# A change to a kernel

A Trainium2 kernel in raw Bass. Each change is traced through the code before it is run; then its result is given, and at the end why.

## The inputs

From the reference program:

~~~python
D_MODEL = 1024
BATCH = 1
SEQ = 256
DEPTH = 2
CHUNK = 64
WINDOW = 128
WINDOW_CHUNKS = WINDOW // CHUNK
EPS = 1e-6
NEG_INF = -1e30
N_Q_HEADS = 8
N_KV_HEADS = 2
HEAD_DIM = 64
ATTN_WIDTH = N_Q_HEADS * HEAD_DIM
KV_WIDTH = N_KV_HEADS * HEAD_DIM
GLA_HEADS = 4
GLA_WIDTH = D_MODEL - ATTN_WIDTH
GLA_HEAD_V = GLA_WIDTH // GLA_HEADS
GLA_KEY_WIDTH = GLA_WIDTH // 2
GLA_HEAD_K = GLA_KEY_WIDTH // GLA_HEADS
GATE_RANK = 16
GATE_TAU = 16.0
D_FF = 2816
IN_COLS = ATTN_WIDTH + 2 * KV_WIDTH + 2 * GLA_KEY_WIDTH + GLA_WIDTH + GATE_RANK + GLA_WIDTH
kernel_name = "hymba_swa_sink_gla_macaron"
_drawn_inputs = setup_inputs
def setup_inputs(seed: int = 0) -> dict:
    key = jax.random.key(seed)
    ks = jax.random.split(key, 24)
    nrm = lambda k, shape, scale: jax.random.normal(k, shape, jnp.float32) * scale
    gain = lambda k, shape: 1.0 + 0.02 * jax.random.normal(k, shape, jnp.float32)
    L, D, F = DEPTH, D_MODEL, D_FF
    return {
        "x": jax.random.normal(ks[0], (BATCH, SEQ, D), jnp.float32),
        "ffn1_norm": gain(ks[1], (L, D)),
        "ffn1_w_gate": nrm(ks[2], (L, D, F), D ** -0.5),
        "ffn1_w_up": nrm(ks[3], (L, D, F), D ** -0.5),
        "ffn1_w_down": nrm(ks[4], (L, F, D), F ** -0.5),
        "mix_norm": gain(ks[5], (L, D)),
        "w_in": nrm(ks[6], (L, D, IN_COLS), D ** -0.5),
        "attn_sinks": nrm(ks[7], (L, N_Q_HEADS), 0.5),
        "attn_out_norm": gain(ks[8], (L, ATTN_WIDTH)),
        "gla_gate_up": nrm(ks[9], (L, GATE_RANK, GLA_KEY_WIDTH), GATE_RANK ** -0.5),
        "gla_gate_bias": nrm(ks[10], (L, GLA_KEY_WIDTH), 0.1),
        "gla_out_norm": gain(ks[11], (L, GLA_HEAD_V)),
        "w_out": nrm(ks[12], (L, D, D), D ** -0.5),
        "ffn2_norm": gain(ks[13], (L, D)),
        "ffn2_w_gate": nrm(ks[14], (L, D, F), D ** -0.5),
        "ffn2_w_up": nrm(ks[15], (L, D, F), D ** -0.5),
        "ffn2_w_down": nrm(ks[16], (L, F, D), F ** -0.5),
        "final_norm": gain(ks[17], (D,)),
    }
def setup_inputs(seed=0):
    import zlib
    import numpy as np
    out = dict(_drawn_inputs(seed))
    spreads = {}
    factors = {'ffn1_norm': 3.634,
     'attn_out_norm': 13.384,
     'gla_gate_bias': 2.728,
     'gla_out_norm': 20.429,
     'ffn2_norm': 6.114,
     'final_norm': 8.248,
     'attn_sinks': 4.845}
    for name, (base, spread) in spreads.items():
        noise = np.random.default_rng([zlib.crc32(name.encode()), seed]).standard_normal(out[name].shape)
        drawn = base * np.exp(spread * noise) if base else spread * noise
        out[name] = __import__('jax').numpy.asarray(drawn.astype(out[name].dtype))
    for name, factor in factors.items():
        out[name] = (out[name] * factor).astype(out[name].dtype)
    return out
~~~

## The kernel

This version passes the check below. Parts that the changes do not touch are left out, as marked.

~~~python
from contextlib import ExitStack
import concourse.bass as bass
from concourse import mybir
F32 = mybir.dt.float32
F32R = mybir.dt.float32r
I32 = mybir.dt.int32
ALU = mybir.AluOpType
ACT = mybir.ActivationFunctionType
AX = mybir.AxisListType
P = 128
SEQ = 256
D = 1024
DEPTH = 2
KT = D // P
TT = SEQ // P
FF = 2816
UC = 256
GROUPS = FF // UC
FT = UC // P
CHUNK = 64
NCH = SEQ // CHUNK
HEADS = 8
HD = 64
GH = 4
DK = 64
RANK = 16
TAU = 16.0
EPS = 1e-6
SLOT = KT * UC
WIDE = UC + RANK
C_Q, C_K = 0, 512
C_QG, C_KG, C_VG, C_RG = 768, 1024, 1280, 1808
G_MIX, G_FFN2, G_NEXT = 0, KT, 2 * KT
G_ATT = 3 * KT
G_BIAS = G_ATT + 4
G_GLA = G_BIAS + 2
G_SINK = G_GLA + 1
G_UP = G_SINK + HEADS
NPAR = G_UP + 256
SEEN = 320
K_DIST, K_MASK, K_ID = 0, SEEN, SEEN + P
NCST = K_ID + P
FU = 3 * GROUPS
MU = 15
LU = 2 * FU + MU
FFN_TURN = (0, (FU + MU) // 3)
MIX_TURN = FU // 3
TURNS = LU // 3
FIRST = [(0,), (1,), (2, 3), (4, 5), (6, 7)]
LAST = len(FIRST) - 1
QUEUED = 2
WO_K = [(0,), (1,), (2, 3), (4,), (5,), (6, 7)]
WIDTH = [SLOT, KT * WIDE] + [SLOT] * 7 + [D * len(ks) for ks in WO_K]
(M_KV, M_V1, M_Q0, M_Q1, M_QG, M_KG, M_V0, M_R0, M_R1, M_WO) = range(10)
PAIRED = [M_Q0, M_Q1, M_WO, M_WO + 1, M_WO + 2]
STEP = 32
STACK = 3 * STEP
BLOCKS = ((1, 64, 192), (0, 256, 128))
ST = 1
WARM = 11
SETS = 6
KEEP = 10
ENDS = [(0, 2), (2, 4), (4, 5), (5, 6), (6, 8)]
RS = 8
MAGIC = float(0x5F3759DF)
def head(s):
    return s // 2 + 4 * (s % 2)
def trunk(nc, xt, par_d, gain0_d, cst_d, fg, fu, fd, w_in, w_out, out):
    ctx = ExitStack()
    with ctx:
        def sb(name, shape, dt=F32):
            return ctx.enter_context(nc.sbuf_tensor(name, shape, dt))
        def sem(name):
            return ctx.enter_context(nc.semaphore(name))
# ... lines 75 to 123 left out
        S = sb("S", [P, HEADS, 3 * P])
        PT = sb("PT", [P, HEADS, 3 * P])
# ... lines 126 to 128 left out
        L = sb("L", [P, HEADS, 2])
# ... lines 130 to 132 left out
        AT = sb("AT", [P, 8, P])
# ... lines 134 to 139 left out
        def o_tile(tt, h):
            return ps[1 + h % 2][:, tt * UC + h // 2 * P:tt * UC + (h // 2 + 1) * P]
# ... lines 142 to 144 left out
        ps = [ctx.enter_context(nc.psum_tensor(f"ps{i}", [P, 512], F32)) for i in range(8)]
        acc = [ps[4 + i][:, :].rearrange("p (m t) -> p m t", m=2) for i in range(4)]
        def tiles(bank):
            return ps[bank][:, :].rearrange("p (m t) -> p m t", m=2)
        def split_views(slot, width, halves):
            r, h, lo = raw[:, slot, 0:width], whi[:, slot, 0:width], wlo[:, slot, 0:width]
            if halves:
                r = r.rearrange("p (h n c) -> p h n c", h=2, c=HD)
                h, lo = (w.rearrange("p (n h c) -> p h n c", h=2, c=HD) for w in (h, lo))
            return r, h, lo
        ident = cst[:, K_ID:K_ID + P]
        dist = cst[:, K_DIST:K_DIST + SEEN]
        mask = cst[:, K_MASK:K_MASK + P].bitcast(I32)
# ... lines 158 to 186 left out
        ss_done = sem("ss_done")
        rs_step = sem("rs_step")
# ... lines 189 to 195 left out
        s_up, up_step = sem("up_loaded"), sem("up_step")
        vt_ps, va_ev, logit_ps = sem("vt_ps"), sem("va_ev"), sem("logit_ps")
        z_ev, gate_act, lg_done, la_done, b_done, bd_done = (
            sem(n) for n in ("z_ev", "gate_act", "lg_done", "la_done", "b_done", "bd_done"))
        eb_done, enb_done, eend_done = sem("eb_done"), sem("enb_done"), sem("eend_done")
        qg_ev, qe_done, kg_ev, ke_done, kend_done = (
            sem(n) for n in ("qg_ev", "qe_done", "kg_ev", "ke_done", "kend_done"))
        sc_ps, S_ev, max_done, soft_step, nm_done, ds_done = (
            sem(n) for n in ("sc_ps", "S_ev", "max_done", "soft_step", "nm_done", "ds_done"))
        exp_done, es_done, inv_step, pn_done = (
            sem(n) for n in ("exp_done", "es_done", "inv_step", "pn_done"))
        ket_ps, ket_ev, pt_ps, pt_ev, pv_ps, at_ev = (
            sem(n) for n in ("ket_ps", "ket_ev", "pt_ps", "pt_ev", "pv_ps", "at_ev"))
        v_ev, A_ps, A_ev, upd_ps, st_done = (sem(n) for n in ("v_ev", "A_ps", "A_ev", "upd_ps", "st_done"))
        sg_done, o_ps, og_done, og_ps = (sem(n) for n in ("sg_done", "o_ps", "og_done", "og_ps"))
        asq_done, asum_done, ass_done, rA_ps = (
            sem(n) for n in ("asq_done", "asum_done", "ass_done", "rA_ps"))
        osq_done = sem("osq_done")
        am_done, mhi_done, mlo_done = sem("am_done"), sem("mhi_done"), sem("mlo_done")
        scaled_done = sem("scaled_done")
        s_fin = [sem(f"fin{p}") for p in range(len(ENDS))]
        s_out = sem("stored")
        block = ctx.enter_context(nc.Block())
        def first_piece(q, u, ks, signal):
            w, c = ((fg[0], 0), (fu[0], 0), (fg[0], UC), (fu[0], UC))[u]
            q.dma_start(raw[:, u % 3, ks[0] * UC:(ks[-1] + 1) * UC].rearrange("p (k c) -> p k c", k=len(ks)),
                        w[0, ks[0] * P:(ks[-1] + 1) * P, c:c + UC].rearrange("(k p) c -> p k c", p=P)
                        ).then_inc(signal, 16)
        @block.sync
        def _(sp):
            def load(slot, turn, src, width, shape):
                sp.wait_ge(lo_done, 3 * turn + slot - 2)
                sp.sem_inc(waits_met, 1)
                dst = raw[:, slot, 0:width]
                if shape:
                    dst = dst.rearrange(*shape[0], **shape[1])
                sp.dma_start(dst, src).then_inc(loaded[slot], 16)
            by_k = (("p (k c) -> p k c",), dict(k=KT))
            by_f = (("p (k c) -> p k c",), dict(k=FT))
            def up_unit(w, l, g):
                return w[bass.ds(l, 1), :, bass.ds(g * UC, UC)].rearrange("a (k p) c -> p (a k) c", p=P)
            def down_unit(w, l, g):
                return w[bass.ds(l, 1), bass.ds(g * UC, UC), :].rearrange("a (k p) c -> p (a k) c", p=P)
            def group0(f, l, turn):
                load(0, turn, up_unit(fg[f], l, 0), SLOT, by_k)
                load(1, turn, up_unit(fu[f], l, 0), SLOT, by_k)
            def group(f, l, g, turn):
                load(2, turn + g - 1, up_unit(fg[f], l, g), SLOT, by_k)
                load(0, turn + g, up_unit(fu[f], l, g), SLOT, by_k)
                load(1, turn + g, down_unit(fd[f], l, g - 1), SLOT, by_f)
            sp.dma_start(gain0[:, :], gain0_d).then_inc(s_gain0, 16)
            for p, ks in enumerate(FIRST):
                sp.dma_start(resid[:, ks[0]:ks[-1] + 1, :], xt[:, ks[0]:ks[-1] + 1, :]).then_inc(s_x[p], 16)
                for u in range(3):
                    if u or p >= QUEUED:
                        first_piece(sp, u, ks, s_piece[u][p])
            sp.dma_start(cst[:, :], cst_d).then_inc(s_cst, 16)
            for p in range(KT // 2):
                if p + 1 < LAST:
                    sp.wait_ge(lo_piece, 3 * (p + 1) + 1)
                else:
                    sp.wait_ge(lo_done, 1)
                sp.sem_inc(waits_met, 1)
                first_piece(sp, 3, (2 * p, 2 * p + 1), s_fourth[p])
            for l in range(DEPTH):
                t0 = l * TURNS
                if l:
                    load(0, t0 + 1, up_unit(fu[0], l, 1), SLOT, by_k)
                load(1, t0 + 1, down_unit(fd[0], l, 0), SLOT, by_f)
                sp.wait_ge(xlo_done, KT * (3 * l + 1))
                sp.sem_inc(waits_met, 1)
                sp.dma_start(par[:, :], par_d[bass.ds(l, 1), :, :].rearrange("a p n -> p (a n)")).then_inc(s_par, 16)
                if l:
                    sp.wait_ge(up_step, 2 * l)
                else:
                    sp.wait_ge(s_set, SETS)
                sp.sem_inc(waits_met, 1)
                for n in range(3):
                    sp.dma_start(up32[n * STEP:n * STEP + RANK, :], par_d[bass.ds(l, 1), 0:RANK, G_UP:G_UP + 256].rearrange(
                        "a p n -> p (a n)")).then_inc(s_up, 16)
                with sp.Fori(2, GROUPS) as g:
                    group(0, l, g, t0)
                load(2, t0 + GROUPS - 1, down_unit(fd[0], l, GROUPS - 1), SLOT, by_f)
                tm = t0 + MIX_TURN
                wi = w_in[bass.ds(l, 1), :, :].rearrange("a (k p) c -> p (a k) c", p=P)
                cols = {M_KV: C_K, M_V1: C_VG + UC, M_QG: C_QG, M_KG: C_KG, M_V0: C_VG,
                        M_R0: C_RG, M_R1: C_RG + UC}
                for i in range(MU):
                    if i in cols:
                        n = WIDTH[i] // KT
                        src, shape = wi[:, :, cols[i]:cols[i] + n], by_k
                    elif i in PAIRED:
                        if i in (M_Q0, M_Q1):
                            c = C_Q + (i - M_Q0) * P
                            dst = raw[:, i % 3, 0:SLOT].rearrange("p (h k c) -> p h k c", h=2, k=KT)
                            halves = [(dst[:, h], wi[:, :, c + h * 4 * HD:c + h * 4 * HD + P]) for h in range(2)]
                        else:
                            ks = WO_K[i - M_WO]
                            wo = w_out[bass.ds(l, 1), 0:512, :].rearrange("a (h j p) c -> h p (a j) c", h=2, p=HD)
                            halves = [(raw[HD * h:HD * h + HD, i % 3, 0:WIDTH[i]].rearrange(
                                "p (k c) -> p k c", k=len(ks)), wo[h, :, ks[0]:ks[-1] + 1, :]) for h in range(2)]
                        sp.wait_ge(lo_done, 3 * (tm + i // 3) + i % 3 - 2)
                        sp.sem_inc(waits_met, 1)
                        sp.dma_start(*halves[0]).then_inc(half_loaded[i % 3], 16)
                        sp.dma_start(*halves[1]).then_inc(loaded[i % 3], 16)
                        continue
                    else:
                        ks = WO_K[i - M_WO]
                        shape = (("p (k c) -> p k c",), dict(k=len(ks)))
                        src = w_out[bass.ds(l, 1), ks[0] * P:(ks[-1] + 1) * P, :].rearrange(
                            "a (k p) c -> p (a k) c", p=P)
                    load(i % 3, tm + i // 3, src, WIDTH[i], shape)
                t1 = t0 + FFN_TURN[1]
                group0(1, l, t1)
                with sp.Fori(1, GROUPS) as g:
                    group(1, l, g, t1)
                load(2, t1 + GROUPS - 1, down_unit(fd[1], l, GROUPS - 1), SLOT, by_f)
                if l < DEPTH - 1:
                    group0(0, l + 1, t0 + TURNS)
                    load(2, t0 + TURNS, up_unit(fg[0], l + 1, 1), SLOT, by_k)
            for n in (0, 1, 3):
                a, b = ENDS[n]
                sp.wait_ge(s_fin[n], 1)
                sp.dma_start(out[:, a:b, :], sq[:, a:b, :]).then_inc(s_out, 16)
            sp.wait_ge(s_out, 16 * len(ENDS))
        @block.tensor
        def _(pe):
            def three(o, w_hi, w_lo, x_hi, x_lo, start, stop):
                pe.matmul(o, w_hi, x_hi, start=start, stop=False, skip_group_check=True)
                pe.matmul(o, w_hi, x_lo, start=False, stop=False, skip_group_check=True)
                return pe.matmul(o, w_lo, x_hi, start=False, stop=stop, skip_group_check=True)
            def split_ready(slot, turn):
                pe.wait_ge(lo_done, 3 * turn + slot + 1)
            def weights(slot, k, per, a, n):
                return (whi[:, slot, k * per + a:k * per + a + n], wlo[:, slot, k * per + a:k * per + a + n])
            def sum_of(m, alone):
                return tiles(2)[:, 0, :] if alone and m == KT - 1 else acc[m // 2][:, m % 2, :]
            def up_tile(o, slot, ft):
                for k in range(KT):
                    w_hi, w_lo = weights(slot, k, UC, ft * P, P)
                    last = three(o, w_hi, w_lo, xhi[:, k, :], xlo[:, k, :], k == 0, k == KT - 1)
                return last
            def up(slot, turn, bank):
                split_ready(slot, turn)
                for ft in range(FT):
                    last = up_tile(tiles(bank)[:, ft, :], slot, ft)
                last.then_inc(unit_done, 1)
            def down(slot, turn, hb, first, alone=False, halves=False):
                if halves:
                    pe.wait_ge(half_split, 1)
                else:
                    split_ready(slot, turn)
                for ft in range(FT):
                    if halves and ft:
                        split_ready(slot, turn)
                    for m in range(KT):
                        w_hi, w_lo = weights(slot, ft, D, m * P, P)
                        last = three(sum_of(m, alone), w_hi, w_lo, hhi[hb][:, ft, :], hlo[hb][:, ft, :],
                                     first and ft == 0 and (m % 2 == 0 or (alone and m == KT - 1)), False)
                last.then_inc(unit_done, 1)
            def finish(slot, turn, per_k, x_hi, x_lo):
                split_ready(slot, turn)
                for m in range(KT):
                    for n, (h, lo) in enumerate(zip(x_hi, x_lo)):
                        w_hi, w_lo = weights(slot, n, per_k, m * P, P)
                        last = three(sum_of(m, False), w_hi, w_lo, h, lo, False, n == len(x_hi) - 1)
                    if m == KT - 1:
                        last.then_inc(unit_done, 1)
                    elif m % 2:
                        last.then_inc(acc_pair, 1)
            def finish_two(turn, grp):
                def add(m, slot, ft, stop=False):
                    w_hi, w_lo = weights(slot, ft, D, m * P, P)
                    return three(sum_of(m, True), w_hi, w_lo, hhi[slot - 1][:, ft, :], hlo[slot - 1][:, ft, :], False, stop)
                split_ready(1, turn)
                for m in range(KT):
                    add(m, 1, 0)
                for ms in ((0, 1), (2, 3), (4, 5), (6,), (7,)):
                    for m in ms:
                        last = add(m, 1, 1)
                    if ms[0] == 0:
                        pe.wait_ge(hlo_done, grp + GROUPS)
                        split_ready(2, turn)
                    elif ms[0] == KT - 1:
                        last.then_inc(unit_done, 1)
                    for m in ms:
                        add(m, 2, 0)
                        last = add(m, 2, 1, stop=True)
                    last.then_inc(unit_done if ms[0] == KT - 1 else acc_pair, 1)
            def square_sums(v):
                pe.wait_ge(sqsum_done, v + 1)
                for t in range(TT):
                    last = pe.matmul(ps[3][:, t:t + 1], sqsum[:, t * P:(t + 1) * P], ones[:, 0:1],
                                     start=True, stop=True, skip_group_check=True)
                last.then_inc(ss_done, 1)
            def spread(o, call, y, n):
                pe.wait_ge(rs_step, RS * (call + 1))
                for i in range(n):
                    last = pe.transpose(o[i // 4][:, i % 4 * P:(i % 4 + 1) * P], y[:, i:i + 1].to_broadcast([P, P]), ident)
                return last
            def half_rows(bank, a=0):
                pe.transpose(ps[bank][:, a:a + HD], ident[0:HD, :], ident[0:HD, 0:HD])
            def spread_r(call, y):
                spread([ps[3][:, 256:512]], call, y, TT).then_inc(rb_ps, 1)
            def up_pairs(bank, slot, v):
                for p in range(KT // 2):
                    for ft in range(FT):
                        for k in (2 * p, 2 * p + 1):
                            if ft == 0:
                                pe.wait_ge(xlo_done, KT * v + k + 1)
                            w_hi, w_lo = weights(slot, k, UC, ft * P, P)
                            last = three(tiles(bank)[:, ft, :], w_hi, w_lo, xhi[:, k, :], xlo[:, k, :],
                                         k == 0 and ft == 0, k == KT - 1)
                last.then_inc(unit_done, 1)
            def piece_hi(u, p, bank):
                if p < LAST:
                    pe.wait_ge(hi_piece, 3 * p + u + 1)
                else:
                    pe.wait_ge(hi_done, u + 1)
                for k in FIRST[p]:
                    for ft in range(FT):
                        pe.matmul(tiles(bank)[:, ft, :], weights(u, k, UC, ft * P, P)[0], xhi[:, k, :],
                                  start=k == 0 and ft == 0, stop=False, skip_group_check=True)
            def piece_lo(u, p, bank):
                for k in FIRST[p]:
                    pe.wait_ge(xlo_done, k + 1)
                    for ft in range(FT):
                        pe.matmul(tiles(bank)[:, ft, :], weights(u, k, UC, ft * P, P)[0], xlo[:, k, :],
                                  start=False, stop=False, skip_group_check=True)
                if p < LAST:
                    pe.wait_ge(lo_piece, 3 * p + u + 1)
                else:
                    split_ready(u, 0)
                for k in FIRST[p]:
                    for ft in range(FT):
                        last = pe.matmul(tiles(bank)[:, ft, :], weights(u, k, UC, ft * P, P)[1], xhi[:, k, :],
                                         start=False, stop=k == KT - 1, skip_group_check=True)
                if p == LAST:
                    last.then_inc(unit_done, 1)
                elif u == 0:
                    last.then_inc(first_free, 1)
            def first_units():
                for p in range(len(FIRST)):
                    piece_hi(0, p, 2)
                    if p < 2:
                        piece_hi(1, p, 7)
                    piece_lo(0, p, 2)
                    if p == LAST:
                        square_sums(0)
                    if p >= 2:
                        piece_hi(1, p, 7)
                    piece_hi(2, p, 0)
                    piece_lo(1, p, 7)
                    if p == LAST:
                        pe.wait_ge(s_cst, 16)
                        spread_r(0, rs_y)
                        half_rows(5)
                    piece_lo(2, p, 0)
                for p in range(KT // 2):
                    if p < KT // 2 - 1:
                        pe.wait_ge(lo_piece, 3 * LAST + p + 1)
                    else:
                        split_ready(0, 1)
                    for ft in range(FT):
                        for k in (2 * p, 2 * p + 1):
                            w_hi, w_lo = weights(0, k, UC, ft * P, P)
                            last = three(tiles(1)[:, ft, :], w_hi, w_lo, xhi[:, k, :], xlo[:, k, :],
                                         k == 0 and ft == 0, k == KT - 1)
                last.then_inc(unit_done, 1)
            def begin_ffn(v, t):
                split_ready(0, t)
                up_pairs(2, 0, v)
                split_ready(1, t)
                pe.wait_ge(resid_up, 4 * (v + 1))
                up_tile(tiles(7)[:, 0, :], 1, 0)
                square_sums(v)
                up_tile(tiles(7)[:, 1, :], 1, 1).then_inc(unit_done, 1)
            def ffn(f, l):
                t = l * TURNS + FFN_TURN[f]
                v = 3 * l + 2 * f
                grp = (2 * l + f) * GROUPS
                if l == 0 and f == 0:
                    first_units()
                else:
                    split_ready(2, t)
                    up_tile(tiles(0)[:, 0, :], 2, 0)
                    spread_r(5 * l + 4 * f, rs_y)
                    half_rows(1)
                    up_tile(tiles(0)[:, 1, :], 2, 1).then_inc(unit_done, 1)
                    up(0, t + 1, 1)
                pe.wait_ge(hlo_done, grp + 1)
                if f:
                    pe.wait_ge(resid_up, 4 * (3 * l + 3))
                else:
                    pe.wait_ge(resid_up, 4 * (3 * l + 1))
                alone = f == 1 and l == DEPTH - 1
                down(1, t + 1, 0, True, alone, l == 0 and f == 0)
                with pe.Fori(2, GROUPS - alone) as g:
                    pe.wait_ge(a_done, grp + g)
                    up(2, t + g - 1, 0)
                    pe.wait_ge(u_done, grp + g)
                    up(0, t + g, 1)
                    pe.wait_ge(hlo_done, grp + g)
                    down(1, t + g, 0, False, alone)
                if alone:
                    g = GROUPS - 1
                    pe.wait_ge(a_done, grp + g)
                    up(2, t + g - 1, 0)
                    pe.wait_ge(u_done, grp + g)
                    up(0, t + g, 1)
                    pe.wait_ge(hlo_done, grp + g)
                    finish_two(t + g, grp)
                    return
                pe.wait_ge(hlo_done, grp + GROUPS)
                finish(2, t + GROUPS - 1, D, [hhi[1][:, i, :] for i in range(FT)],
                       [hlo[1][:, i, :] for i in range(FT)])
            def project(i, t, o, between=None):
                slot, turn = i % 3, t + i // 3
                split_ready(slot, turn)
                for ft in range(FT):
                    last = up_tile(o[:, ft, :], slot, ft)
                    if ft == 0 and between:
                        between()
                last.then_inc(unit_done, 1)
            def project_tokens(i, t, outs, between=None):
                slot, turn = i % 3, t + i // 3
                split_ready(slot, turn)
                per = WIDTH[i] // KT
                for tt in range(TT):
                    for k in range(KT):
                        w_hi, w_lo = weights(slot, k, per, 0, per)
                        x = slice(tt * P, (tt + 1) * P)
                        last = three(outs[tt], xhi[:, k, x], xlo[:, k, x], w_hi, w_lo, k == 0, k == KT - 1)
                    if tt == 0 and between:
                        between()
                last.then_inc(unit_done, 1)
            def scores(s, l):
                j, b, bank = s // 2, HD * (s % 2), 4 + s % 4
                if s >= 4:
                    pe.wait_ge(S_ev, HEADS * l + s - 3)
                for t, a, n in BLOCKS:
                    last_key = (t + 1) * P
                    last = pe.matmul(ps[bank][:, a:a + n], qT[b:b + HD, j, t * P:(t + 1) * P],
                                     kv[b:b + HD, 0, last_key - n:last_key],
                                     start=True, stop=True, skip_group_check=True)
                last.then_inc(sc_ps, 1)
            def turn_probs(s, l):
                bank = 5 + s % 3
                pe.wait_ge(pn_done, HEADS * l + s + 1)
                if s < 3:
                    pe.wait_ge(S_ev, HEADS * (l + 1))
                else:
                    pe.wait_ge(pt_ev, HEADS * l + s - 2)
                for b in range(3):
                    last = pe.transpose(ps[bank][:, b * P:(b + 1) * P], S[:, s, b * P:(b + 1) * P], ident)
                last.then_inc(pt_ps, 1)
            def mix(l):
                t = l * TURNS + MIX_TURN
                v = 3 * l + 1
                ev = l + 1
                split_ready(0, t)
                up_pairs(0, 0, v)
                project_tokens(M_V1, t, [ps[1][:, 0:WIDE], ps[2][:, 0:WIDE]], lambda: square_sums(v))
                pe.wait_ge(resid_up, 4 * (v + 1))
                spread_r(5 * l + 1, rcol)
                def rank_tokens():
                    pe.wait_ge(rb_done, v + 1)
                    pe.wait_ge(lr_hi, 2 * ev)
                    pe.wait_ge(lr_lo, ev)
                    for tt in range(TT):
                        last = pe.transpose(ps[3][0:STACK, tt * P:(tt + 1) * P], lr_tok[:, tt, :], ident)
                    last.then_inc(lr_ps, 1)
                project(M_Q0, t, tiles(7), rank_tokens)
                pe.wait_ge(kv_ev, ev)
                pe.wait_ge(lr_ev, ev)
                for tt in range(TT):
                    last = pe.transpose(ps[3][:, tt * P:(tt + 1) * P], kv[:, 1, tt * P:(tt + 1) * P], ident)
                last.then_inc(vt_ps, 1)
                pe.wait_ge(up_step, 2 * ev)
                for j in range(2):
                    last = pe.matmul(tiles(4)[:, j, :], up_w[:, j * P:(j + 1) * P], glr[:, :],
                                     start=True, stop=True, skip_group_check=True)
                last.then_inc(logit_ps, 1)
                project(M_Q1, t, tiles(0))
                pe.wait_ge(q_ev, 2 * l + 1)
                pe.wait_ge(z_ev, 2 * ev)
                for s in range(4):
                    scores(s, l)
                pe.wait_ge(v_ev, 4 * l + 2)
                project(M_QG, t, tiles(1))
                pe.wait_ge(q_ev, 2 * l + 2)
                for s in range(4, HEADS):
                    scores(s, l)
                project(M_KG, t, tiles(2))
                project_tokens(M_V0, t, [ps[0][:, 0:UC], ps[0][:, UC:2 * UC]])
                pe.wait_ge(va_ev, ev)
                pe.wait_ge(S_ev, HEADS * ev)
                pe.wait_ge(ke_done, ev)
                pe.wait_ge(qe_done, ev)
                for j in range(2):
                    for tt in range(TT):
                        for h in (2 * j, 2 * j + 1):
                            b, c = DK * (h % 2), (2 * j + tt) * P
                            last = pe.matmul(ps[3 + h % 2][:, c:c + P], ke[b:b + DK, j, tt * P:(tt + 1) * P],
                                             qe[b:b + DK, j, tt * P:(tt + 1) * P],
                                             start=True, stop=True, skip_group_check=True)
                            if j == 1 and tt == TT - 1:
                                last.then_inc(A_ps, 1)
                pe.wait_ge(qg_ev, ev)
                pe.wait_ge(kend_done, ev)
                for j in range(2):
                    for tt in range(TT):
                        last = pe.transpose(ps[1][:, (2 * j + tt) * P:(2 * j + tt + 1) * P],
                                            kend[:, j, tt * P:(tt + 1) * P], ident)
                last.then_inc(ket_ps, 1)
                for s in range(HEADS):
                    turn_probs(s, l)
                for j in range(4):
                    bank = (7, 5)[j // 2]
                    pe.wait_ge(pt_ev, HEADS * l + max(2 * j + 2, (6, 7)[j // 2]))
                    for s in (2 * j, 2 * j + 1):
                        b = HD * (s % 2)
                        o = tiles(bank)[b:b + HD, j % 2, :]
                        pe.matmul(o[:, 0:P], va[:, 0, b:b + HD], PT[:, s, 2 * P:3 * P],
                                  start=True, stop=True, skip_group_check=True)
                        pe.matmul(o[:, P:2 * P], va[:, 0, b:b + HD], PT[:, s, 0:P],
                                  start=True, stop=False, skip_group_check=True)
                        last = pe.matmul(o[:, P:2 * P], va[:, 1, b:b + HD], PT[:, s, P:2 * P],
                                         start=False, stop=True, skip_group_check=True)
                    if j % 2:
                        last.then_inc(pv_ps, 1)
                pe.wait_ge(ket_ev, ev)
                pe.wait_ge(v_ev, 4 * ev)
                pe.wait_ge(pt_ev, HEADS * ev)
                pe.sem_inc(waits_met, 1)
                for c in range(3):
                    if c == 1:
                        pe.wait_ge(A_ev, 2 * ev)
                        pe.sem_inc(waits_met, 1)
                    for h in range(GH):
                        j, b, r = h // 2, DK * (h % 2), CHUNK * (c % 2)
                        o = ps[(6, 4, 6)[c]][b:b + DK, (c // 2 * 2 + j) * P:(c // 2 * 2 + j + 1) * P]
                        last = pe.matmul(o, ket[r:r + CHUNK, 2 * j + c // 2, b:b + DK],
                                         vg[r:r + CHUNK, c // 2, h * P:(h + 1) * P],
                                         start=True, stop=True, skip_group_check=True)
                last.then_inc(upd_ps, 1)
                def attention_sums():
                    pe.wait_ge(asum_done, ev)
                    for tt in range(TT):
                        last = pe.matmul(ps[3][:, tt:tt + 1], sqsum_a[:, tt * P:(tt + 1) * P], ones[:, 0:1],
                                         start=True, stop=True, skip_group_check=True)
                    last.then_inc(ass_done, 1)
                project_tokens(M_R0, t, [ps[0][:, 0:UC], ps[0][:, UC:2 * UC]], attention_sums)
                pe.wait_ge(kg_ev, ev)
                for tt in range(TT):
                    for h in range(GH):
                        pe.matmul(o_tile(tt, h), AT[:, 4 * (h % 2) + 2 * (h // 2) + tt, :], vg[:, tt, h * P:(h + 1) * P],
                                  start=tt == 0 and h < 2, stop=False, skip_group_check=True)
                spread([ps[3][:, 256:512]], 5 * l + 2, rs_y, TT).then_inc(rA_ps, 1)
                pe.wait_ge(st_done, 5 * ev)
                for c in range(1, NCH):
                    for h in range(GH):
                        j, b, r = h // 2, DK * (h % 2), CHUNK * (c % 2)
                        last = pe.matmul(o_tile(c // 2, h)[r:r + CHUNK, :], qe[b:b + DK, j, c * CHUNK:(c + 1) * CHUNK],
                                         Sta[b:b + DK, c - 1, j, :], start=False, stop=True, skip_group_check=True)
                        if c == NCH - 1 and h >= 2:
                            last.then_inc(o_ps, 1)
                pe.wait_ge(sg_done, 4 * l + 2)
                project_tokens(M_R1, t, [ps[0][:, 0:UC], ps[0][:, UC:2 * UC]])
                pe.wait_ge(at_ev, 2 * ev)
                for i in range(M_WO, MU - 1):
                    slot, turn = i % 3, t + i // 3
                    split_ready(slot, turn)
                    ks = WO_K[i - M_WO]
                    if ks[0] < 4:
                        pe.wait_ge(mlo_done, 4 * l + 1 + ks[0] // 2)
                    else:
                        pe.wait_ge(mlo_done, 4 * l + 3)
                    for n, k in enumerate(ks):
                        for m in range(KT):
                            w_hi, w_lo = weights(slot, n, D, m * P, P)
                            last = three(acc[m // 2][:, m % 2, :], w_hi, w_lo, mixhi[k], mixlo[k],
                                         k == 0 and m % 2 == 0, False)
                    last.then_inc(unit_done, 1)
                    if i == M_WO + 1:
                        pe.wait_ge(og_done, 2 * ev)
                        for h in range(GH):
                            for tt in range(TT):
                                last = pe.transpose(ps[3 * (h // 2)][:, (h % 2 * TT + tt) * P:(h % 2 * TT + tt + 1) * P],
                                                    o_tok[:, tt, h * P:(h + 1) * P], ident)
                            if h % 2:
                                last.then_inc(og_ps, 1)
                        half_rows(1)
                pe.wait_ge(mlo_done, 4 * ev)
                i, ks = MU - 1, WO_K[-1]
# ... lines 691 to 703 left out
            def column_sums(squares, first=False, last=False):
                for t in range(TT):
                    done = pe.matmul(ps[3][:, t:t + 1], squares[:, t * P:(t + 1) * P], ones[:, 0:1],
                                     start=first and t == 0, stop=last, skip_group_check=True)
                return done
            def tile_sums(m, **flags):
                pe.wait_ge(sq_done, 2 * (3 * DEPTH - 1) + m - 2)
                return column_sums(sq[:, m, :], **flags)
# ... lines 712 to 715 left out
            for _ in range(KEEP):
                pe.transpose(ps[1][:, 0:P], ident, ident)
            spread_r(5 * DEPTH, rs_y)
            spread([ps[0]], 5 * DEPTH, rs_y, TT).then_inc(rb_ps, 1)
        @block.scalar
        def _(act):
            def split_hi(slot, turn, width=SLOT, halves=False):
                act.wait_ge(loaded[slot], 16 * (turn if slot else turn - 1))
                act.wait_ge(unit_done, ST + 3 * turn + slot - 2)
                r, h, _ = split_views(slot, width, halves)
                nc.scalar.activation(h, r, ACT.Copy).then_inc(hi_done, 1)
            def first_hi(u, p):
                act.wait_ge(s_piece[u][p], 16)
                c = slice(FIRST[p][0] * UC, (FIRST[p][-1] + 1) * UC)
                nc.scalar.activation(whi[:, u, c], raw[:, u, c], ACT.Copy
                                     ).then_inc(hi_piece if p < LAST else hi_done, 1)
            def fourth_hi(p):
                act.wait_ge(s_fourth[p], 16)
                if p + 1 < LAST:
                    act.wait_ge(first_free, p + 2)
                else:
                    act.wait_ge(unit_done, ST + 1)
                c = slice(2 * p * UC, (2 * p + 2) * UC)
                nc.scalar.activation(whi[:, 0, c], raw[:, 0, c], ACT.Copy
                                     ).then_inc(hi_piece if p < KT // 2 - 1 else hi_done, 1)
            def half_hi(ft):
                act.wait_ge(loaded[1], 16)
                act.wait_ge(unit_done, ST + 2)
                c = slice(ft * D, (ft + 1) * D)
                nc.scalar.activation(whi[:, 1, c], raw[:, 1, c], ACT.Copy).then_inc(hi_done if ft else half_up, 1)
            def gains(v, gain):
                for p in range(KT // 2):
                    act.wait_ge(resid_up, 4 * v + p + 1)
                    for m in (2 * p, 2 * p + 1):
                        nc.scalar.activation(xhi[:, m, :], resid[:, m, :], ACT.Copy,
                                             scale=gain[:, m:m + 1]).then_inc(xhi_done, 1)
            def squares():
                for half in range(2):
                    four = slice(4 * half, 4 * half + 4)
                    nc.scalar.activation(sq[:, four, :], resid[:, four, :], ACT.Square).then_inc(sq_done, 1)
            def silu(n):
                act.wait_ge(a_done, n + 1)
                nc.scalar.activation(s32[:, :, :], a32[:, :, :], ACT.Silu).then_inc(silu_done, 1)
            def h_hi(hb, n, turn=None):
                act.wait_ge(h_done, n + 1)
                if turn is not None:
                    act.wait_ge(unit_done, ST + 3 * turn + 2)
                nc.scalar.activation(hhi[hb][:, :, :], h32[:, :, :], ACT.Copy).then_inc(hhi_done, 1)
            def ffn(f, l, after):
                t = l * TURNS + FFN_TURN[f]
                grp = (2 * l + f) * GROUPS
                if l or f:
                    split_hi(0, t + 1)
                    split_hi(1, t + 1)
                    silu(grp)
                    h_hi(0, grp)
                else:
                    silu(0)
                    half_hi(0)
                    h_hi(0, 0)
                    half_hi(1)
                with act.Fori(1, GROUPS - 1) as g:
                    split_hi(2, t + g)
                    silu(grp + g)
                    split_hi(0, t + g + 1)
                    h_hi(0, grp + g, t + g)
                    split_hi(1, t + g + 1)
                g = GROUPS - 1
                split_hi(2, t + g)
                silu(grp + g)
                h_hi(1, grp + g)
                after()
# ... lines 788 to 790 left out
                def split_mix(i):
                    if i in PAIRED:
                        in_slot = [u for u in PAIRED if u % 3 == i % 3]
                        act.wait_ge(half_loaded[i % 3], 16 * (len(in_slot) * l + in_slot.index(i) + 1))
                    split_hi(i % 3, t + i // 3, WIDTH[i], halves=i in (M_Q0, M_Q1))
                def v_out(i, outs):
                    act.wait_ge(unit_done, ST + 3 * t + i + 1)
                    h = UC * (i == M_V1)
                    for tt in range(TT):
                        nc.scalar.activation(vg[:, tt, h:h + UC], outs[tt], ACT.Copy, scale=rcol[:, tt:tt + 1]
                                             ).then_inc(v_ev, 1)
# ... lines 802 to 831 left out
                def exps(half):
                    act.wait_ge(nm_done, 2 * l + half + 1)
                    for s in range(4 * half, 4 * half + 4):
                        for tt, a, n in BLOCKS:
                            e = nc.scalar.activation(S[:, s, a:a + n], S[:, s, a:a + n], ACT.Exp,
                                                     bias=nm[:, s, tt:tt + 1], accum_out=L[:, s, tt:tt + 1])
                        e.then_inc(exp_done, 1)
                    act.wait_ge(ds_done, 2 * l + half + 1)
                    nc.scalar.activation(es[:, 4 * half:4 * half + 4, :], ds[:, 4 * half:4 * half + 4, :],
                                         ACT.Exp).then_inc(es_done, 1)
                def probs_out(s):
                    act.wait_ge(pt_ps, HEADS * l + s + 1)
                    nc.scalar.copy(PT[:, s, :], ps[5 + s % 3][:, 0:3 * P]).then_inc(pt_ev, 1)
# ... lines 845 to 861 left out
                def gate_out(i):
                    act.wait_ge(unit_done, ST + 3 * t + i + 1)
                    c = UC * (i == M_R1)
                    for tt in range(TT):
                        nc.scalar.activation(sg_tok[:, tt, c:c + UC], ps[0][:, tt * UC:(tt + 1) * UC], ACT.Silu,
                                             scale=rcol[:, tt:tt + 1]).then_inc(sg_done, 1)
# ... lines 868 to 907 left out
                def to_mixer():
                    split_hi(0, t0 + MIX_TURN, WIDTH[0])
                    split_hi(1, t0 + MIX_TURN, WIDTH[1])
                    act.wait_ge(s_par, 16 * (l + 1))
                    gains(3 * l + 1, par[:, G_MIX:G_MIX + KT])
# ... lines 913 to 920 left out
                def to_next():
                    if l < DEPTH - 1:
                        split_hi(0, t0 + TURNS)
                        split_hi(1, t0 + TURNS)
                        gains(3 * l + 3, par[:, G_NEXT:G_NEXT + KT])
                        split_hi(2, t0 + TURNS)
                        squares()
                ffn(1, l, to_next)
            v = 3 * DEPTH
            def scaled(m):
                nc.scalar.activation(work[:, m, :], resid[:, m, :], ACT.Copy,
                                     scale=par[:, G_NEXT + m:G_NEXT + m + 1]).then_inc(scaled_done, 1)
# ... lines 933 to 945 left out
        def _(dve):
            def split_lo(slot, turn, width=SLOT, halves=False):
                dve.wait_ge(hi_done, 3 * turn + slot + 1)
                r, h, lo = split_views(slot, width, halves)
                nc.vector.tensor_tensor(lo, r, h.bitcast(F32), ALU.subtract).then_inc(lo_done, 1)
            def gain_lo(v, m, gain):
                dve.wait_ge(xhi_done, KT * v + m + 1)
                nc.vector.scalar_tensor_tensor(out=xlo[:, m, :], in0=resid[:, m, :], scalar=gain[:, m:m + 1],
                                               in1=xhi[:, m, :].bitcast(F32), op0=ALU.mult, op1=ALU.subtract
                                               ).then_inc(xlo_done, 1)
            def first_lo(u, p):
                if p < LAST:
                    dve.wait_ge(hi_piece, 3 * p + u + 1)
                else:
                    dve.wait_ge(hi_done, u + 1)
                c = slice(FIRST[p][0] * UC, (FIRST[p][-1] + 1) * UC)
                nc.vector.tensor_tensor(wlo[:, u, c], raw[:, u, c], whi[:, u, c].bitcast(F32), ALU.subtract
                                        ).then_inc(lo_piece if p < LAST else lo_done, 1)
            def fourth_lo(p):
                if p < KT // 2 - 1:
                    dve.wait_ge(hi_piece, 3 * LAST + p + 1)
                else:
                    dve.wait_ge(hi_done, 4)
                c = slice(2 * p * UC, (2 * p + 2) * UC)
                nc.vector.tensor_tensor(wlo[:, 0, c], raw[:, 0, c], whi[:, 0, c].bitcast(F32), ALU.subtract
                                        ).then_inc(lo_piece if p < KT // 2 - 1 else lo_done, 1)
            def half_lo(ft):
                if ft:
                    dve.wait_ge(hi_done, 5)
                else:
                    dve.wait_ge(half_up, 1)
                c = slice(ft * D, (ft + 1) * D)
                nc.vector.tensor_tensor(wlo[:, 1, c], raw[:, 1, c], whi[:, 1, c].bitcast(F32), ALU.subtract
                                        ).then_inc(lo_done if ft else half_split, 1)
# ... lines 980 to 996 left out
                def then(k, ins):
                    ins.then_inc(rs_step, 1)
                    if k < RS:
                        dve.wait_ge(rs_step, base + k)
# ... lines 1001 to 1013 left out
            def add_eps(o, x, y, count):
                return nc.vector.scalar_tensor_tensor(out=o, in0=x, scalar=EPS * count / P, in1=y,
                                                      op0=ALU.add, op1=ALU.add)
            def norm_r(v, call, y):
                dve.wait_ge(ss_done, v + 1)
                rsqrt(call, ps[3][:, 0:TT], TT, D, y[:, 0:TT])
            def flat(a, b):
                return sq[:, a:b, :].rearrange("p m t -> p (m t)")
            def sum_squares(v, steps):
                dve.wait_ge(sq_done, 2 * v)
                nc.vector.tensor_tensor(flat(0, 4), flat(0, 4), flat(4, 8), ALU.add).then_inc(sum_step, 1)
                dve.wait_ge(sum_step, steps + 1)
                nc.vector.tensor_tensor(flat(0, 2), flat(0, 2), flat(2, 4), ALU.add).then_inc(sum_step, 1)
                dve.wait_ge(sum_step, steps + 2)
                add_eps(sqsum[:, :], sq[:, 0, :], sq[:, 1, :], D).then_inc(sqsum_done, 1)
            def norm_b(v):
                dve.wait_ge(rb_ps, v + 1)
                nc.vector.tensor_copy(rB[:, :], ps[3][:, 256:512]).then_inc(rb_done, 1)
            def r_tiles(n):
                return rB[:, :].unsqueeze(1).to_broadcast([P, n, SEQ])
            def gate_out(n, unit, bank=0):
                dve.wait_ge(unit_done, ST + unit + 1)
                nc.vector.tensor_tensor(a32[:, :, :], tiles(bank), r_tiles(2), ALU.mult).then_inc(a_done, 1)
            def up_out(n, unit, bank=1):
                dve.wait_ge(unit_done, ST + unit + 1)
                nc.vector.tensor_tensor(u32[:, :, :], tiles(bank), r_tiles(2), ALU.mult).then_inc(u_done, 1)
                dve.wait_ge(u_done, n + 1)
                dve.wait_ge(silu_done, n + 1)
                nc.vector.tensor_tensor(h32[:, :, :], s32[:, :, :], u32[:, :, :], ALU.mult).then_inc(h_done, 1)
            def h_lo(hb, n):
                dve.wait_ge(hhi_done, n + 1)
                nc.vector.tensor_tensor(hlo[hb][:, :, :], h32[:, :, :], hhi[hb][:, :, :].bitcast(F32),
                                        ALU.subtract).then_inc(hlo_done, 1)
            def stacked_weights(l):
                dve.wait_ge(s_up, 48 * (l + 1))
                if l:
                    dve.wait_ge(logit_ps, l)
                nc.vector.tensor_copy(up_w[:, :], up32[:, :]).then_inc(up_step, 1)
                dve.wait_ge(up_step, 2 * l + 1)
                low = slice(2 * STEP, STACK)
                nc.vector.tensor_tensor(up_w[low, :], up32[low, :], up_w[low, :].bitcast(F32),
                                        ALU.subtract).then_inc(up_step, 1)
            def ffn(f, l, v, after):
                t = l * TURNS + FFN_TURN[f]
                grp = (2 * l + f) * GROUPS
                if l or f:
                    norm_r(v, 5 * l + 4 * f, rs_y)
                    split_lo(0, t + 1)
                    norm_b(v)
                    dve.wait_ge(rb_done, v + 1)
                    gate_out(grp, 3 * t, 2)
                    up_out(grp, 3 * t + 1, 7)
                    split_lo(1, t + 1)
                    h_lo(0, grp)
                else:
                    fourth_lo(0)
                    norm_r(0, 0, rs_y)
                    fourth_lo(1)
                    norm_b(0)
                    dve.wait_ge(rb_done, 1)
                    gate_out(0, 0, 2)
                    fourth_lo(2)
                    up_out(0, 1, 7)
                    fourth_lo(3)
                    h_lo(0, 0)
                    half_lo(0)
                    half_lo(1)
                with dve.Fori(1, GROUPS - 1) as g:
                    split_lo(2, t + g)
                    gate_out(grp + g, 3 * (t + g) - 1)
                    split_lo(0, t + g + 1)
                    up_out(grp + g, 3 * (t + g))
                    h_lo(0, grp + g)
                    split_lo(1, t + g + 1)
                g = GROUPS - 1
                split_lo(2, t + g)
                gate_out(grp + g, 3 * (t + g) - 1)
                up_out(grp + g, 3 * (t + g))
                h_lo(1, grp + g)
                if f == 0:
                    stacked_weights(l)
                after()
            def mix(l):
# ... lines 1097 to 1099 left out
                def split_mix(i):
                    split_lo(i % 3, t + i // 3, WIDTH[i], halves=i in (M_Q0, M_Q1))
                def done(i):
                    dve.wait_ge(unit_done, ST + 3 * t + i + 1)
# ... lines 1104 to 1119 left out
                nc.vector.tensor_copy(glr[:, :], ps[3][0:STACK, 0:SEQ]).then_inc(lr_ev, 1)
                def q_out(half, bank):
                    nc.vector.scalar_tensor_tensor(out=qT[:, 2 * half:2 * half + 2, :], in0=tiles(bank),
                                                   scalar=HD ** -0.5, in1=r_tiles(2), op0=ALU.mult, op1=ALU.mult
                                                   ).then_inc(q_ev, 1)
                done(M_Q0)
# ... lines 1126 to 1129 left out
                def biased(s):
                    dve.wait_ge(sc_ps, HEADS * l + s + 1)
                    nc.vector.scalar_tensor_tensor(out=S[:, s, 64:384], in0=dist, scalar=2.0 ** -(head(s) + 1),
                                                   in1=ps[4 + s % 4][:, 64:384], op0=ALU.mult, op1=ALU.add
                                                   ).then_inc(S_ev, 1)
# ... lines 1135 to 1290 left out
                def to_mixer():
                    split_lo(0, t0 + MIX_TURN, WIDTH[0])
                    dve.wait_ge(s_par, 16 * (l + 1))
                    residual(3 * l + 1, 3 * (t0 + MIX_TURN) - 1, 0.5, par[:, G_MIX:G_MIX + KT])
                    split_lo(1, t0 + MIX_TURN, WIDTH[1])
                def to_next():
                    if l < DEPTH - 1:
                        split_lo(0, t0 + TURNS)
                        residual(3 * l + 3, 3 * (t0 + TURNS) - 1, 0.5, par[:, G_NEXT:G_NEXT + KT])
                        split_lo(1, t0 + TURNS)
                        sum_squares(3 * l + 3, 7 * l + 8)
                        split_lo(2, t0 + TURNS)
# ... lines 1303 to 1310 left out
            v = 3 * DEPTH
            def last_residual(a, b, bank):
                x = resid[:, a:b, :]
                nc.vector.scalar_tensor_tensor(out=x, in0=tiles(bank)[:, 0:b - a, :], scalar=0.5, in1=x,
                                               op0=ALU.mult, op1=ALU.add).then_inc(resid_up, 1)
            for p in range(3):
# ... lines 1317 to 1337 left out
            def add(o, a, b):
                return nc.gpsimd.tensor_tensor(o, a, b, ALU.add)
            def flat(a, b):
                return sq[:, a:b, :].rearrange("p m t -> p (m t)")
# ... lines 1342 to 1352 left out
def _layouts(a):
    import numpy as np
    def tiles(g):
        return np.ascontiguousarray(g.reshape(-1, P).T)
    x = np.ascontiguousarray(a["x"][0].T.reshape(KT, P, SEQ).transpose(1, 0, 2))
    par = np.zeros((DEPTH, P, NPAR), np.float32)
    for l in range(DEPTH):
        par[l, :, G_MIX:G_MIX + KT] = tiles(a["mix_norm"][l])
        par[l, :, G_FFN2:G_FFN2 + KT] = tiles(a["ffn2_norm"][l])
        par[l, :, G_NEXT:G_NEXT + KT] = tiles(a["ffn1_norm"][l + 1] if l + 1 < DEPTH else a["final_norm"])
        att = a["attn_out_norm"][l].reshape(2, 4, HD)
        par[l, :, G_ATT:G_ATT + 4] = att.transpose(0, 2, 1).reshape(P, 4)
        par[l, :, G_BIAS:G_BIAS + 2] = tiles(a["gla_gate_bias"][l])
# ... lines 1366 to 1382 left out
def kernel(**inputs):
# ... lines 1384 to 1393 left out
    ap = {n: nc.dram_tensor(f"in_{n}", v.shape, F32, kind="ExternalInput").ap() for n, v in arrays.items()}
    out = nc.dram_tensor("out_x", (P, KT, SEQ), F32, kind="ExternalOutput").ap()
# ... lines 1396 to 1401 left out
~~~

## The check

Each version is built for the chip and then run in the instruction-level simulator with its race detector on. The run must end, and the outputs must be finite and agree with the reference within bounds. A version can fail by a data race, a semaphore race, a deadlock, NaN or inf, wrong values, a read of memory that it has not written, or a refusal by the build. The simulator fills memory that was never written with NaN and refuses most reads of bytes that still belong to an earlier tile. The race detector takes semaphore waits and drains, with what follows from them, as order. Queue order serves between TensorE's matmuls and transposes, except in the row-tile case below; on another engine it does not order a compute instruction's write after an earlier compute instruction's read, whatever the distance. It also counts as data races, when nothing orders them, two engines on one PSUM bank and 32-partition quadrant, reads included; two matmuls from different row tiles of one tiling mode into one bank and quadrant; and two Pool instructions in which different Q7 cores both read or both write the same 16 partitions, the cores being counted from each operand's start partition. A wait on an engine's compute instruction covers its earlier compute instructions. Most reads of SBUF or PSUM bytes last written under another tensor's name are refused, padding included.

## Change 1, to the kernel above

~~~diff
--- before.py
+++ after.py
@@ -393,8 +393,8 @@
                 for i in range(n):
                     last = pe.transpose(o[i // 4][:, i % 4 * P:(i % 4 + 1) * P], y[:, i:i + 1].to_broadcast([P, P]), ident)
                 return last
-            def half_rows(bank, a=0):
-                pe.transpose(ps[bank][:, a:a + HD], ident[0:HD, :], ident[0:HD, 0:HD])
+            def half_rows(bank):
+                pe.transpose(ps[bank][:, 0:HD], ident[0:HD, :], ident[0:HD, 0:HD])
             def spread_r(call, y):
                 spread([ps[3][:, 256:512]], call, y, TT).then_inc(rb_ps, 1)
             def up_pairs(bank, slot, v):
@@ -469,6 +469,7 @@
                 pe.wait_ge(resid_up, 4 * (v + 1))
                 up_tile(tiles(7)[:, 0, :], 1, 0)
                 square_sums(v)
+                half_rows(5)
                 up_tile(tiles(7)[:, 1, :], 1, 1).then_inc(unit_done, 1)
             def ffn(f, l):
                 t = l * TURNS + FFN_TURN[f]
@@ -480,7 +481,6 @@
                     split_ready(2, t)
                     up_tile(tiles(0)[:, 0, :], 2, 0)
                     spread_r(5 * l + 4 * f, rs_y)
-                    half_rows(1)
                     up_tile(tiles(0)[:, 1, :], 2, 1).then_inc(unit_done, 1)
                     up(0, t + 1, 1)
                 pe.wait_ge(hlo_done, grp + 1)
~~~

### Trace

1. The hunks in diff order.
 - Hunk 1: `half_rows(bank, a=0)` becomes `half_rows(bank)`; its output `ps[bank][:, a:a + HD]` becomes `ps[bank][:, 0:HD]`.
 - Hunk 2: `begin_ffn` gains `half_rows(5)` after `square_sums(v)`, between the two `up_tile` calls into bank 7. It writes bank 5, columns 0:64, and reads `ident`.
 - Hunk 3: `ffn` loses `half_rows(1)` between `spread_r` and the second bank-0 tile. No semaphore or wait moves.

2. Signature. The printed calls are `half_rows(5)` in `first_units`, `half_rows(1)` after `M_WO + 1` in `mix`, and the new one. None passes `a`, and the old default gave the same columns 0:64. Lines 691 to 703 and 712 to 715 are left out, so a call there is unseen.

3. Operand legality. The input `ident[0:HD, :]` is 64 partitions by 128 columns and the identity is 64 by 64, so the output is 128 partitions by 64 fp32, 256 bytes of one 2 KiB bank. `first_units` issues this same shape to bank 5. `ident` is part of `cst`, for which PE waits with `pe.wait_ge(s_cst, 16)` in `first_units`, before any `begin_ffn`.

4. Does DVE or ACT still read bank 5 when the new transpose writes it? Bank 5 is `acc[1]`, sums m = 2 and 3. `begin_ffn` first runs `pe.wait_ge(resid_up, 4 * (v + 1))`. For v = 2 the value is 12, for v = 3 it is 16, for v = 5 it is 24. The body of `residual` is left out, but `gains` waits `4 * v + p + 1` for pair p, so there are four increments per residual and the wait takes all of them. The same wait admits `up_tile(tiles(7)[:, 0, :], ...)` into bank 7, which is `acc[3]`. Older bank-5 users in `mix` were the scores (`S_ev`), the turned probabilities (`pt_ev`) and the attention product (`pe.wait_ge(at_ev, 2 * ev)` before the output projection). All precede the sums that the residual consumed.

5. Does a reader touch bank 5 during the new transpose? At the start of the feed-forward, `norm_r` and `norm_b` read bank 3, `gate_out(grp, 3 * t, 2)` bank 2 and `up_out(grp, 3 * t + 1, 7)` bank 7. Bank 5 has no printed reader until the sums are finished.

6. Can the leftover identity values or `has_written` bits enter a sum? The next writes to bank 5 come from `down(1, t + 1, 0, True, ...)`. At ft = 0, m = 2 the flag `first and ft == 0 and m % 2 == 0` is true, so the first matmul starts with a clear. The Trainium skill's PSUM page says such a matmul clears the bits of the whole 2 KiB bank over the quadrants written; M is 128, so all four. m = 3 then finds clear bits and overwrites columns 256:512; ft = 1 and later groups add. With `alone` (l = 1, f = 1) only m = 7 moves, to bank 2, so m = 2 still starts bank 5. The last trip ends in `finish` or `finish_two` with no new start.

7. Is the bank-7 work disturbed? The clear by the transpose is confined to bank 5. `up_tile` for ft = 0 has completed its eight k steps in issue before it, and ft = 1 starts itself at k = 0. Bank 3, holding the square sums at columns 0:2, is untouched.

8. Row tiles. The new transpose uses rows 0 to 63. Bank 5 sees rows 64 to 127 from `scores` with s = 1 and 5 (b = 64). Scores of the same layer were drained through `S_ev`. For v = 3 the next layer's scores come after the feed-forward, where PE waits `hlo_done`, which depends on later PE `unit_done`; a wait on an engine's compute instruction covers its earlier compute instructions. Matmuls of `down` use all 128 rows, a different mode, and PE waits `hlo_done, grp + 1` before them, which follows the `unit_done` after the transpose. Ordered.

9. Did the removed `half_rows(1)` provide anything? It had no increment. `up(0, t + 1, 1)` writes both halves of bank 1 with `k == 0` as start, so bank 1 needs no earlier write. `spread_r` puts `rb_ps` on its own last transpose, and `norm_b` waits for it; `ss_done` likewise sits on the last square-sum matmul. No count changes.

10. Weighing. The riskiest access is the write of bank 5 after the residual; `pe.wait_ge(resid_up, 4 * (v + 1))` closes it before, and the start at m = 2 closes it after. Only an unseen two-argument call remains open. The forecast is a pass.

Verdict before the run: it passes the check (chance of passing: 94 in 100).

### Result

The version passed the check.

## Why change 1 passed

A near version failed with a data race:

~~~text
PsumBankConflict: PSUM bank conflict (core 0): DVE READ(ps3) and the earlier PE WRITE(ps3) both use PSUM bank 3, partitions 0-31, and nothing orders them: the earlier instruction is PE instruction #2430 and engine DVE is only synchronized with PE instructions through #2429.
Prior Instruction I-1884 :  PE Matmult out=[dt.float32@ps3_set+256:[[512, 128], [1, 64]]] in=[dt.float32@cst_set+448:[[576, 64], [1, 64]], dt.float32@cst_set+448:[[576, 64], [1, 128]]] start_tensor_calc=True stop_tensor_calc=True is_transpose=True tile_size=(64, 128) tile_position=(0, 0) 
[cut]
~~~

From that version to this one:

~~~diff
--- before.py
+++ after.py
@@ -394,6 +394,6 @@
                     last = pe.transpose(o[i // 4][:, i % 4 * P:(i % 4 + 1) * P], y[:, i:i + 1].to_broadcast([P, P]), ident)
                 return last
-            def half_rows(bank, a=0):
-                pe.transpose(ps[bank][:, a:a + HD], ident[0:HD, :], ident[0:HD, 0:HD])
+            def half_rows(bank):
+                pe.transpose(ps[bank][:, 0:HD], ident[0:HD, :], ident[0:HD, 0:HD])
             def spread_r(call, y):
                 spread([ps[3][:, 256:512]], call, y, TT).then_inc(rb_ps, 1)
@@ -470,5 +470,5 @@
                 up_tile(tiles(7)[:, 0, :], 1, 0)
                 square_sums(v)
-                half_rows(3, 256)
+                half_rows(5)
                 up_tile(tiles(7)[:, 1, :], 1, 1).then_inc(unit_done, 1)
             def ffn(f, l):
~~~

The added transpose carries no increment and sits after `last.then_inc(ss_done, 1)` in `square_sums(v)`, so whatever bank it writes must have no reader released by that increment. DVE waits in `norm_r` with `dve.wait_ge(ss_done, v + 1)` and then reads `ps[3][:, 0:TT]`. With `half_rows(5)` the write goes to bank 5, which that reader does not touch. Earlier readers of bank 5's sums are ordered before it by `pe.wait_ge(resid_up, 4 * (v + 1))`, and `down` restarts the bank at m = 2 with a start flag, so the leftover values never enter a sum.

The near version wrote `half_rows(3, 256)`: bank 3, columns 256 to 319. The message names the PE transpose with output `ps3_set+256`, input of 64 partitions, and a DVE read of ps3, with DVE "only synchronized with PE instructions through #2429", one before the transpose, #2430. That fits `square_sums` ending at #2429; the DVE read is likely the one in `norm_r`, since the message is cut. Disjoint columns do not help. The rule, in the message and in the Trainium skill's PSUM page, is bank by 32-partition quadrant: two engines there need an order.

On a chip. No chip run of this version is shown, and a pass in the simulator leaves that open.

The trace in hindsight. The forecast was right. Steps 4 to 6 decided it: the `resid_up` wait, no reader of bank 5 meanwhile, and the start at m = 2. Step 5 placed `norm_r` on bank 3, the hazard the near version met, without noting that `ss_done` releases it before the transpose. Step 4 leaned on the left-out `residual`; step 2 left unseen calls open, which the pass settles.

To carry over. When a PE instruction without an increment is added after a matmul that signals another engine, check that its output bank and quadrants are not those which the signalled engine now reads, whatever the columns.
